# A change to a kernel

A Trainium2 kernel in Tile. Each change is traced through the code before it is run; then its result is given, and at the end why.

## The inputs

From the reference program:

~~~python
D_MODEL = 2048
BATCH = 1
SEQ = 256
DEPTH = 1
DEC_BATCH = 8
DEC_SEQ = 1
PAST_LEN = 2048
PAGE_SIZE = 128
POOL_WIDTH = D_MODEL // 4
POOL_WINDOWS = (2, 4, 8, 16)
POOL_GROUPS = len(POOL_WINDOWS)
POOL_GROUP_DIM = POOL_WIDTH // POOL_GROUPS
POOL_BUF = max(POOL_WINDOWS) - 1
LRU_WIDTH = D_MODEL // 2
LRU_BLOCKS = 8
LRU_BLOCK_DIM = LRU_WIDTH // LRU_BLOCKS
LRU_CONV = 4
LRU_C = 8.0
CONF_WIDTH = D_MODEL // 4
CONF_CONV = 31
D_FF = 4 * D_MODEL
N_BRANCH = 3
IN_COLS = POOL_WIDTH + 2 * LRU_WIDTH + 2 * CONF_WIDTH
EPS = 1e-6
kernel_name = "hybrid_pool_rglru_conformer_step"
~~~

The reference program's inputs, by name, type and shape:

~~~text
x_prompt: float32 [1, 256, 2048]
x_sample: float32 [8, 1, 2048]
state_pool: float32 [1, 8, 15, 512]
state_lru_conv: float32 [1, 8, 3, 1024]
state_lru_h: float32 [1, 8, 1024]
state_conf_conv: float32 [1, 8, 30, 512]
g_mix: float32 [1, 2048]
w_in: float32 [1, 2048, 3584]
w_pool_grp: float32 [1, 4, 128, 128]
pool_scale: float32 [1, 512]
w_pool_br: float32 [1, 512, 2048]
w_lru_conv: float32 [1, 4, 1024]
b_lru_conv: float32 [1, 1024]
w_lru_a: float32 [1, 8, 128, 128]
b_lru_a: float32 [1, 1024]
w_lru_x: float32 [1, 8, 128, 128]
b_lru_x: float32 [1, 1024]
lru_lambda: float32 [1, 1024]
w_lru_br: float32 [1, 1024, 2048]
w_conf_conv: float32 [1, 31, 512]
b_conf_conv: float32 [1, 512]
g_conf: float32 [1, 512]
b_conf: float32 [1, 512]
w_conf_br: float32 [1, 512, 2048]
w_gate: float32 [1, 2048, 6144]
b_gate: float32 [1, 6144]
w_out: float32 [1, 2048, 2048]
g_mlp: float32 [1, 2048]
w_up: float32 [1, 2048, 8192]
w_down: float32 [1, 8192, 2048]
g_final: float32 [2048]
~~~

## The kernel

This version passes the check below.

~~~python
from contextlib import ExitStack
import numpy as np
import concourse.bass as bass
import concourse.tile as tile
from concourse import mybir
from concourse._compat import with_exitstack
F32 = mybir.dt.float32
F32R = mybir.dt.float32r
AF = mybir.ActivationFunctionType
ALU = mybir.AluOpType
AX = mybir.AxisListType
P = 128
D = 2048
TP = 256
TS = 8
N = TP + TS
KD = D // P
EPS = 1e-6
GELU_C = 1.5957691216057308
GELU_K = 0.044715
_PARAMS = [("g_mix", 16), ("pool_scale", 4), ("w_lru_conv", 32), ("b_lru_conv", 8), ("b_lru_a", 8),
           ("b_lru_x", 8), ("lru_lambda", 8), ("w_conf_conv", 124), ("b_conf_conv", 4), ("g_conf", 4),
           ("b_conf", 4), ("b_gate", 48), ("g_mlp", 16), ("g_final", 16), ("count", 16)]
PCOL, _at = {}, 0
for _n, _c in _PARAMS:
    PCOL[_n] = (_at, _at + _c)
    _at += _c
NPAR = _at
S_POOL, S_LC, S_CC, S_H = 0, 512, 768, 1760
S_IN = 1824
O_POOL, O_LC, O_CC, O_H = 1824, 1884, 1908, 2028
S_OUT = 2036
CH = 1024
NRAW = 6
NHI = 3
TAPS = 14
AHEAD = 2
def weight_plan():
    plan = []
    def dense(name, k, m):
        plan.append(("dense", name, k, m))
    for m in (1, 2, 6, 5):
        dense("w_in", 16, m)
    plan.append(("lru", None, 0, 0))
    for m in (0, 3, 4):
        dense("w_in", 16, m)
    for g in (0, 1):
        for br in range(3):
            dense("w_gate", 16, br * 4 + g)
            if (g, br) == (0, 0):
                plan.append(("grp", None, 0, 0))
    for g in range(4):
        if g >= 2:
            for br in range(3):
                dense("w_gate", 16, br * 4 + g)
        dense("w_pool_br", 4, g)
        dense("w_lru_br", 8, g)
        dense("w_conf_br", 4, g)
    for m in range(4):
        dense("w_out", 16, m)
    for q in range(4):
        for m in range(4):
            dense("w_up", 16, q * 4 + m)
        for m in range(4):
            plan.append(("dense", "w_down", (q * 16, 16), m))
    return plan
@with_exitstack
def hybrid_step(ctx: ExitStack, tc: tile.TileContext, x_in, par_in, st_in, wall, y_out, st_out):
    nc = tc.nc
    cpool = ctx.enter_context(tc.tile_pool(name="cpool", bufs=1))
    psum = ctx.enter_context(tc.tile_pool(name="psum", bufs=8, space=bass.MemoryType.PSUM))
    ctx.enter_context(tc.manual_schedule())
    def f(ap):
        return ap.bitcast(F32)
    raw = cpool.tile([P, NRAW, CH], F32, name="raw")
    whi = cpool.tile([P, NHI, CH], F32R, name="whi")
    wlo = cpool.tile([P, NHI, CH], F32R, name="wlo")
    X = cpool.tile([P, KD, N], F32, name="X")
    A = cpool.tile([P, 32, N], F32R, name="A")
    B = [cpool.tile([P, 8, N], F32, name=f"tmp{i}", tag=f"B{i}") for i in range(4)]
    L = cpool.tile([P, 16, N], F32R, name="L")
    qtmp = cpool.tile([P, 16 * N], F32, name="qtmp", tag="Q")
    G = cpool.tile([P, 24, N], F32, name="G")
    par = cpool.tile([P, NPAR], F32, name="par")
    st = cpool.tile([P, S_OUT], F32, name="st")
    vext = cpool.tile([P, 4, 30 + TP], F32, name="vext")
    pext = cpool.tile([P, 4, 15 + TP], F32, name="pext")
    rstd = cpool.tile([P, N], F32, name="rstd")
    ones = cpool.tile([P, P], F32, name="ones")
    eps = cpool.tile([P, 1], F32, name="eps")
    sp = cpool.tile([P, 8], F32, name="sp")
    def pv(name, i=None, n=1):
        a, b = PCOL[name]
        return par[:, a:b] if i is None else par[:, a + i:a + i + n]
    def acc():
        return psum.tile([P, 512], F32, name="acc", tag="acc")
    Gf = G.rearrange("p a n -> p (a n)")
    done = set()
    plan = weight_plan()
    chunks = []
    for gi, (kind, name, k, m) in enumerate(plan):
        if kind == "dense":
            n = (k[1] if isinstance(k, tuple) else k) // 2
            chunks += [(gi, c, n) for c in range(n)]
        elif kind == "lru":
            chunks += [(gi, 0, 2), (gi, 1, 2)]
        else:
            chunks += [(gi, 0, 1), None]
    n_pairs = len(chunks) // 2
    def dma_pair(p):
        s = (2 * p) % NRAW
        if p >= n_pairs:
            return
        if p == 0:
            for j in range(4):
                nc.sync.dma_start(raw[:, s + j // 2, (j % 2) * 512:(j % 2 + 1) * 512],
                                  wall[p, :, j * 512:(j + 1) * 512])
                nc.sync.dma_start(X[:, 2 * j:2 * j + 2, :], x_in[:, 2 * j:2 * j + 2, :])
        elif chunks[2 * p + 1] is None:
            nc.sync.dma_start(raw[:, s, :512], wall[p, :, :512])
        else:
            nc.sync.dma_start(raw[:, s:s + 2, :], wall[p].rearrange("p (a c) -> p a c", a=2))
    def split(j):
        if j >= len(chunks) or chunks[j] is None:
            return
        r, h, lo = raw[:, j % NRAW, :], whi[:, j % NHI, :], wlo[:, j % NHI, :]
        size = 512 if j < 2 else CH
        end = 512 if plan[chunks[j][0]][0] == "grp" else CH
        for a in range(0, end, size):
            s = slice(a, min(end, a + size))
            nc.scalar.copy(h[:, s], r[:, s])
            nc.vector.tensor_tensor(lo[:, s], r[:, s], f(h[:, s]), op=ALU.subtract)
    def mm3(ps, whi_t, wlo_t, xh, xl, first, last):
        nc.tensor.matmul(ps[:, :N], whi_t, xh, start=first, stop=False)
        nc.tensor.matmul(ps[:, :N], whi_t, xl, start=False, stop=False)
        nc.tensor.matmul(ps[:, :N], wlo_t, xh, start=False, stop=last)
    queues = {"pool": [], "lru": [], "conf": [], "conf2": []}
    ready_at = dict.fromkeys(queues, 0)
    credit = {"act": 0.0, "dve": 0.0, "pool": 0.0}
    income = {"act": 1.5, "dve": 1.4, "pool": 2.6}
    now = [0]
    delayed = []
    def stage(q, eng, cost, fns, gap=1):
        queues[q].append([eng, cost, list(fns), gap])
    def need(q, flag):
        queues[q].append(flag)
    def mark(q, flag):
        stage(q, "none", 0.0, [lambda: done.add(flag)], 0)
    def later(n, fn):
        delayed.append((now[0] + n, fn))
    def run_bg():
        for item in [d for d in delayed if d[0] <= now[0]]:
            delayed.remove(item)
            item[1]()
        for e in credit:
            credit[e] = min(credit[e] + income[e], income[e])
        for q in ("pool", "conf", "conf2", "lru") if "b_term" in done else ("pool", "lru", "conf", "conf2"):
            todo = queues[q]
            while todo and ready_at[q] <= now[0]:
                if isinstance(todo[0], str):
                    if todo[0] not in done:
                        break
                    todo.pop(0)
                    continue
                eng, cost, fns, gap = todo[0]
                if eng != "none" and credit[eng] <= 0:
                    break
                fns.pop(0)()
                if eng != "none":
                    credit[eng] -= cost
                if not fns:
                    todo.pop(0)
                    ready_at[q] = now[0] + gap
    def spend(**kw):
        for e, c in kw.items():
            credit[e] -= c
    def inverse_root(dst, ps, scale, t):
        nc.scalar.activation(dst, ps, AF.Sqrt, bias=eps, scale=scale)
        nc.vector.reciprocal(dst, dst)
        nc.vector.tensor_scalar(t, ps, scale, EPS, op0=ALU.mult, op1=ALU.add)
        nc.vector.tensor_tensor(t, t, dst, op=ALU.mult)
        nc.vector.tensor_tensor(t, t, dst, op=ALU.mult)
        nc.vector.tensor_scalar(t, t, -0.5, 1.5, op0=ALU.mult, op1=ALU.add)
        nc.vector.tensor_tensor(dst, dst, t, op=ALU.mult)
    def rms_close(total):
        ps = acc()
        nc.tensor.matmul(ps[:, :N], ones, total, start=True, stop=True)
        inverse_root(rstd, ps[:, :N], 1.0, G[:, 19, :])
    def split_scaled(hi, lo, x, g):
        nc.scalar.activation(hi, x, AF.Copy, scale=g)
        nc.vector.scalar_tensor_tensor(lo, x, g, f(hi), op0=ALU.mult, op1=ALU.subtract)
    def split_plain(hi, lo, x):
        nc.scalar.copy(hi, x)
        nc.vector.tensor_tensor(lo, x, f(hi), op=ALU.subtract)
    nc.scalar.dma_start(par[:, :16], par_in[:, :16])
    dma_pair(0)
    nc.vector.memset(ones, 1.0 / D)
    nc.vector.memset(eps, EPS)
    dma_pair(1)
    nc.sync.dma_start(X[:, 8:12, :], x_in[:, 8:12, :])
    dma_pair(2)
    nc.sync.dma_start(X[:, 12:16, :], x_in[:, 12:16, :])
    nc.gpsimd.dma_start(par[:, 16:], par_in[:, 16:])
    nc.gpsimd.dma_start(st[:, :S_IN], st_in)
    el = B[0].rearrange("p a n -> p (a n)")[:, :8 * (TP + 3)].rearrange("p (a n) -> p a n", a=8)
    nc.gpsimd.memset(el[:, :, 0:3], 0.0)
    nc.gpsimd.memset(vext[:, :, 0:30], 0.0)
    nc.gpsimd.memset(pext[:, :, 0:15], 0.0)
    sq_tot = G[:, 20, :]
    def x_tile(k):
        split_scaled(A[:, k, :], A[:, 16 + k, :], X[:, k, :], pv("g_mix", k))
        t = sq_tot if k == 0 else G[:, 21 + k % 3, :]
        if k % 2:
            nc.scalar.activation(t, X[:, k, :], AF.Square)
        else:
            nc.gpsimd.tensor_tensor(t, X[:, k, :], X[:, k, :], op=ALU.mult)
        if k:
            nc.gpsimd.tensor_tensor(sq_tot, sq_tot, t, op=ALU.add)
    def softplus():
        sc = G[:, 17, :]
        t0, t1, t2, w = (sc[:, 8 * i:8 * i + 8] for i in range(4))
        lam = pv("lru_lambda")
        nc.scalar.activation(t0, lam, AF.Abs)
        nc.scalar.activation(w, t0, AF.Exp, scale=-1.0)
        nc.vector.tensor_scalar(t0, w, 2.0, None, op0=ALU.add)
        nc.vector.reciprocal(t1, t0)
        nc.vector.tensor_tensor(t0, w, t1, op=ALU.mult)
        nc.vector.tensor_tensor(t1, t0, t0, op=ALU.mult)
        terms = 10
        nc.vector.memset(t2, 2.0 / (2 * terms + 1))
        for i in range(terms - 1, -1, -1):
            nc.vector.tensor_tensor(t2, t2, t1, op=ALU.mult)
            nc.vector.tensor_scalar(t2, t2, 2.0 / (2 * i + 1), None, op0=ALU.add)
        nc.vector.tensor_tensor(t2, t2, t0, op=ALU.mult)
        nc.vector.tensor_scalar(t0, lam, -1.0, 0.0, op0=ALU.mult, op1=ALU.max)
        nc.vector.tensor_tensor(t2, t2, t0, op=ALU.add)
        nc.vector.tensor_scalar(sp, t2, 4.0, None, op0=ALU.mult)
    st_lc = st[:, S_LC:S_LC + 256].rearrange("p (c b k) -> p c b k", c=8, b=8)
    st_cc = st[:, S_CC:S_CC + 992].rearrange("p (c b k) -> p c b k", c=4, b=8)
    st_po = st[:, S_POOL:S_POOL + 512].rearrange("p (c b k) -> p c b k", c=4, b=8)
    st_h = st[:, S_H:S_H + 64].rearrange("p (c b) -> p c b", c=8)
    XC = G[:, 0:8, :]
    W = 15 + TP
    H, GEL, RA, TM = B
    def two(c):
        return slice(2 * c, 2 * c + 2)
    def lru_x_evac(ct, ps):
        nc.vector.tensor_tensor(el[:, ct, 3:], ps[:, :TP], rstd[:, :TP], op=ALU.mult)
        nc.vector.tensor_tensor(st_lc[:, ct, :, 3], ps[:, TP:N], rstd[:, TP:], op=ALU.mult)
        spend(dve=0.5)
    def lru_conv(cts):
        w0 = PCOL["w_lru_conv"][0]
        def first(ct):
            w = w0 + 4 * ct + 3
            nc.scalar.activation(XC[:, ct, :TP], el[:, ct, 3:], AF.Identity, bias=pv("b_lru_conv", ct),
                                 scale=par[:, w:w + 1])
        def tap(ct, k):
            w = w0 + 4 * ct + k
            nc.vector.scalar_tensor_tensor(XC[:, ct, :TP], el[:, ct, k:k + TP], par[:, w:w + 1], XC[:, ct, :TP],
                                           op0=ALU.mult, op1=ALU.add)
        stage("lru", "act", 0.4, [lambda ct=ct: first(ct) for ct in cts])
        stage("lru", "dve", 0.34, [lambda ct=ct, k=k: tap(ct, k) for ct in cts for k in range(3)], 0)
    def lru_conv_sample():
        tmp = Gf[:, 8 * N:8 * N + 256].rearrange("p (c b k) -> p c b k", c=8, b=8)
        xs = XC[:, :, TP:N]
        def products():
            wb = pv("w_lru_conv").rearrange("p (c k) -> p c k", c=8)[:, :, None, :].to_broadcast([P, 8, 8, 4])
            nc.gpsimd.tensor_tensor(tmp, st_lc, wb, op=ALU.mult)
            nc.gpsimd.tensor_copy(st[:, O_LC:O_LC + 24].rearrange("p (c k) -> p c k", c=8), el[:, :, TP:TP + 3])
        def sums():
            nc.vector.tensor_reduce(xs, tmp, op=ALU.add, axis=AX.X)
            nc.vector.tensor_tensor(xs, xs, pv("b_lru_conv")[:, :, None].to_broadcast([P, 8, 8]), op=ALU.add)
        stage("lru", "pool", 1.0, [products])
        stage("lru", "dve", 0.5, [sums])
    def stage_split(q, n, hi, lo, x, gap=1):
        stage(q, "act", 0.55, [lambda i=i: nc.scalar.copy(hi(i), x(i)) for i in range(n)])
        stage(q, "dve", 0.62, [lambda i=i: nc.vector.tensor_tensor(lo(i), x(i), f(hi(i)), op=ALU.subtract)
                               for i in range(n)], gap)
    def lo_two(t, at=8):
        return lambda c: t[:, at + 2 * c:at + 2 * c + 2, :]
    def hi_two(t):
        return lambda c: t[:, 2 * c:2 * c + 2, :]
    def lru_gate_mm(ct, c, j):
        hi, lo = whi[:, c % NHI, :], wlo[:, c % NHI, :]
        out = []
        for t in range(2):
            s = slice((2 * j + t) * P, (2 * j + t + 1) * P)
            ps = acc()
            mm3(ps, hi[:, s], lo[:, s], L[:, ct, :], L[:, 8 + ct, :], True, True)
            out.append(ps)
        nc.scalar.activation(RA[:, ct, :], out[0][:, :N], AF.Sigmoid, bias=pv("b_lru_a", ct))
        nc.scalar.activation(TM[:, ct, :], out[1][:, :N], AF.Sigmoid, bias=pv("b_lru_x", ct))
        nc.gpsimd.tensor_tensor(XC[:, ct, :], XC[:, ct, :], TM[:, ct, :], op=ALU.mult)
        spend(act=0.8, pool=0.7)
    def lru_tail():
        def tanh(ct):
            nc.scalar.activation(TM[:, ct, :], RA[:, ct, :], AF.Tanh, scale=sp[:, ct:ct + 1])
        def root(c):
            nc.scalar.activation(TM[:, two(c), :], TM[:, two(c), :], AF.Sqrt, scale=4.0)
        def a_of(c):
            nc.vector.tensor_scalar(RA[:, two(c), :], RA[:, two(c), :], 2.0, -1.0, op0=ALU.mult, op1=ALU.add)
        def times(c, t):
            nc.gpsimd.tensor_tensor(TM[:, two(c), :], TM[:, two(c), :], t[:, two(c), :], op=ALU.mult)
        def scan(ct):
            nc.vector.tensor_tensor_scan(H[:, ct, :TP], RA[:, ct, :TP], TM[:, ct, :TP], 0.0,
                                         op0=ALU.mult, op1=ALU.add)
        def sample():
            hs = H[:, :, TP:N]
            nc.gpsimd.tensor_tensor(hs, RA[:, :, TP:N], st_h, op=ALU.mult)
            nc.gpsimd.tensor_tensor(hs, hs, TM[:, :, TP:N], op=ALU.add)
            nc.gpsimd.tensor_copy(st_h, hs)
            nc.gpsimd.tensor_copy(st[:, O_H:O_H + 8], H[:, :, TP - 1])
        stage("lru", "act", 0.4, [lambda ct=ct: tanh(ct) for ct in range(8)])
        stage("lru", "pool", 0.1, [lambda: nc.gpsimd.memset(TM[:, :, 0:1], 1.0)])
        stage("lru", "act", 0.55, [lambda c=c: nc.scalar.activation(RA[:, two(c), :], TM[:, two(c), :], AF.Copy, bias=1.0)
                                   for c in range(4)], 0)
        stage("lru", "act", 0.55, [lambda c=c: root(c) for c in range(4)], 0)
        stage("lru", "dve", 1.7, [lambda ct=ct: nc.vector.reciprocal(RA[:, ct, :], RA[:, ct, :]) for ct in range(8)])
        stage("lru", "pool", 1.26, [lambda c=c: times(c, RA) for c in range(4)])
        stage("lru", "pool", 1.26, [lambda c=c: times(c, XC) for c in range(4)], 0)
        mark("lru", "b_term")
        stage("lru", "dve", 0.35, [lambda c=c: a_of(c) for c in range(4)])
        stage("lru", "dve", 0.6, [lambda ct=ct: scan(ct) for ct in range(8)])
        stage("lru", "pool", 1.0, [sample])
    def gel_evac(ct, ps):
        nc.vector.tensor_tensor(GEL[:, ct, :], ps[:, :N], rstd, op=ALU.mult)
        spend(dve=0.4)
    def gelu(c0):
        cs = (c0, c0 + 1)
        def times(c, dst, t):
            nc.gpsimd.tensor_tensor(dst[:, two(c), :], dst[:, two(c), :], t[:, two(c), :], op=ALU.mult)
        def act(c, src, func, **kw):
            nc.scalar.activation(RA[:, two(c), :], src[:, two(c), :], func, **kw)
        stage("lru", "act", 0.55, [lambda c=c: act(c, GEL, AF.Square) for c in cs], 0)
        stage("lru", "act", 0.55, [lambda c=c: act(c, RA, AF.Copy, bias=1.0, scale=GELU_K) for c in cs])
        stage("lru", "pool", 1.26, [lambda c=c: times(c, RA, GEL) for c in cs])
        stage("lru", "act", 0.55, [lambda c=c: act(c, RA, AF.Sigmoid, scale=GELU_C) for c in cs])
        stage("lru", "pool", 1.26, [lambda c=c: times(c, GEL, RA) for c in cs])
        stage("lru", "pool", 1.26, [lambda c=c: times(c, GEL, H) for c in cs])
        mark("lru", ("gelu", c0))
    CT = G[:, 12:16, :]
    SG = G[:, 16:20, :]
    VC = G[:, 20:24, :]
    def cb_evac(ct, ps):
        nc.vector.tensor_tensor(SG[:, ct, :], ps[:, :N], rstd, op=ALU.mult)
        spend(dve=0.4)
        def rest():
            nc.scalar.activation(SG[:, ct, :], SG[:, ct, :], AF.Sigmoid)
            nc.gpsimd.tensor_tensor(SG[:, ct, :], SG[:, ct, :], rstd, op=ALU.mult)
            spend(act=0.4, pool=0.7)
        later(1 + ct // 2, rest)
    def ca_evac(ct, ps):
        nc.vector.tensor_tensor(vext[:, ct, 30:], ps[:, :TP], SG[:, ct, :TP], op=ALU.mult)
        nc.vector.tensor_tensor(st_cc[:, ct, :, 30], ps[:, TP:N], SG[:, ct, TP:], op=ALU.mult)
        spend(dve=0.5)
    def conf():
        wc = PCOL["w_conf_conv"][0]
        g4 = range(4)
        def start(ct):
            nc.scalar.activation(VC[:, ct, :TP], vext[:, ct, 30:], AF.Identity, bias=pv("b_conf_conv", ct),
                                 scale=par[:, wc + 31 * ct + 30:wc + 31 * ct + 31])
        def tap(ct, k):
            w = wc + 31 * ct + k
            nc.vector.scalar_tensor_tensor(VC[:, ct, :TP], vext[:, ct, k:k + TP], par[:, w:w + 1], VC[:, ct, :TP],
                                           op0=ALU.mult, op1=ALU.add)
        def product(ct, k, dst):
            w = wc + 31 * ct + k
            nc.scalar.activation(dst[:, ct, :TP], vext[:, ct, k:k + TP], AF.Copy, scale=par[:, w:w + 1])
        def gather(dst, src, ct):
            nc.gpsimd.tensor_tensor(dst[:, ct, :TP], dst[:, ct, :TP], src[:, ct, :TP], op=ALU.add)
        tmp = qtmp[:, 7 * W:7 * W + 992].rearrange("p (c b k) -> p c b k", c=4, b=8)
        vs = VC[:, :, TP:N]
        def products():
            wb = pv("w_conf_conv").rearrange("p (c k) -> p c k", c=4)[:, :, None, :].to_broadcast([P, 4, 8, 31])
            nc.gpsimd.tensor_tensor(tmp, st_cc, wb, op=ALU.mult)
            nc.gpsimd.tensor_copy(st[:, O_CC:O_CC + 120].rearrange("p (c k) -> p c k", c=4), vext[:, :, TP:TP + 30])
        def sums():
            nc.vector.tensor_reduce(vs, tmp, op=ALU.add, axis=AX.X)
            nc.vector.tensor_tensor(vs, vs, pv("b_conf_conv")[:, :, None].to_broadcast([P, 4, 8]), op=ALU.add)
        def total(src):
            nc.gpsimd.tensor_tensor(CT[:, 0:2, :], src[:, 0:2, :], src[:, 2:4, :], op=ALU.add)
            nc.gpsimd.tensor_tensor(CT[:, 0, :], CT[:, 0, :], CT[:, 1, :], op=ALU.add)
        kept = []
        def ones_mm():
            kept.append(acc())
            nc.tensor.matmul(kept[-1][:, :N], ones, CT[:, 0, :], start=True, stop=True)
        def wide(i):
            return CT[:, i, None, :].to_broadcast([P, 2, N])
        def act(ct):
            nc.scalar.activation(SG[:, ct, :], VC[:, ct, :], AF.Sigmoid, bias=pv("b_conf", ct), scale=pv("g_conf", ct))
        def affine(ct):
            nc.vector.tensor_scalar(VC[:, ct, :], VC[:, ct, :], pv("g_conf", ct), pv("b_conf", ct),
                                    op0=ALU.mult, op1=ALU.add)
        def mul(ct):
            nc.gpsimd.tensor_tensor(VC[:, ct, :], VC[:, ct, :], SG[:, ct, :], op=ALU.mult)
        q = "conf"
        stage(q, "pool", 2.6, [products])
        stage(q, "act", 0.4, [lambda ct=ct: start(ct) for ct in g4])
        stage(q, "dve", 1.3, [sums])
        mark(q, "conf rows")
        stage(q, "dve", 0.34, [lambda ct=ct, k=k: tap(ct, k) for ct in g4 for k in range(TAPS)])
        for k in range(TAPS, 30):
            dst = SG if k == TAPS else CT
            stage("conf2", "act", 0.4, [lambda ct=ct, k=k, d=dst: product(ct, k, d) for ct in g4])
            if k > TAPS:
                stage("conf2", "pool", 0.7, [lambda ct=ct: gather(SG, CT, ct) for ct in g4], 0)
        mark("conf2", "conf2")
        need(q, "conf2")
        stage(q, "pool", 0.7, [lambda ct=ct: gather(VC, SG, ct) for ct in g4], 0)
        stage(q, "pool", 2.0, [lambda: total(VC)], 2)
        stage(q, "none", 0.0, [ones_mm])
        stage(q, "act", 0.4, [lambda: nc.scalar.activation(CT[:, 2, :], kept[0][:, :N], AF.Copy, scale=4.0)])
        stage(q, "dve", 0.62, [lambda c=c: nc.vector.tensor_tensor(VC[:, two(c), :], VC[:, two(c), :], wide(2),
                                                                   op=ALU.subtract) for c in range(2)])
        stage(q, "act", 0.55, [lambda c=c: nc.scalar.activation(SG[:, two(c), :], VC[:, two(c), :], AF.Square)
                               for c in range(2)])
        stage(q, "pool", 2.0, [lambda: total(SG)], 2)
        stage(q, "none", 0.0, [ones_mm])
        stage(q, "dve", 3.4, [lambda: inverse_root(CT[:, 3, :], kept[1][:, :N], 4.0, CT[:, 1, :])])
        stage(q, "dve", 0.62, [lambda c=c: nc.vector.tensor_tensor(VC[:, two(c), :], VC[:, two(c), :], wide(3),
                                                                   op=ALU.mult) for c in range(2)])
        mark(q, "normed")
        stage(q, "act", 0.45, [lambda ct=ct: act(ct) for ct in g4])
        stage(q, "dve", 0.3, [lambda ct=ct: affine(ct) for ct in g4])
        stage(q, "pool", 0.7, [lambda ct=ct: mul(ct) for ct in g4])
        mark(q, "swished")
        stage_split(q, 2, lambda c: Q(slice(4 + 2 * c, 6 + 2 * c)), lambda c: Q(slice(12 + 2 * c, 14 + 2 * c)),
                    lambda c: VC[:, 2 * c:2 * c + 2, :])
        mark(q, "conf")
    def pool_evac(gi, ps):
        nc.vector.tensor_tensor(pext[:, gi, 15:], ps[:, :TP], rstd[:, :TP], op=ALU.mult)
        nc.vector.tensor_tensor(st_po[:, gi, :, 15], ps[:, TP:N], rstd[:, TP:], op=ALU.mult)
        spend(dve=0.5)
    Sa = qtmp[:, 0:4 * W].rearrange("p (g n) -> p g n", g=4)
    Sb = qtmp[:, 4 * W:7 * W].rearrange("p (g n) -> p g n", g=3)
    DU = G[:, 8:12, :]
    q_at = []
    def Q(s):
        if not q_at:
            q_at.append(cpool.tile([P, 16, N], F32R, name="Q", tag="Q"))
        return q_at[0][:, s, :]
    def pooling():
        def part(i, g0):
            return (pext, Sa, Sb, Sa, Sb)[i][:, g0 - (i in (2, 4)):, :]
        def add(i):
            lo = 1 << i
            dst, src = part(i + 1, i), part(i, i)
            nc.gpsimd.tensor_tensor(dst[:, :, 2 * lo - 1:], src[:, :, 2 * lo - 1:], src[:, :, lo - 1:W - lo],
                                    op=ALU.add)
        def rows():
            nc.gpsimd.tensor_copy(st[:, O_POOL:O_POOL + 60].rearrange("p (c k) -> p c k", c=4),
                                  pext[:, :, TP:TP + 15])
        def diff(gi):
            w = 2 << gi
            s = part(gi + 1, gi)[:, 0, 15:]
            d = DU[:, gi, :]
            u = pext[:, gi, 15:]
            nc.vector.scalar_tensor_tensor(d[:, 16:TP], s[:, 16:], 1.0 / w, u[:, 16:], op0=ALU.mult, op1=ALU.subtract)
            nc.vector.scalar_tensor_tensor(s[:, :16], pv("count"), 1.0 / w, s[:, :16], op0=ALU.max, op1=ALU.mult)
            nc.vector.tensor_tensor(d[:, :16], s[:, :16], u[:, :16], op=ALU.subtract)
            us = st_po[:, gi, :, 15]
            nc.vector.tensor_reduce(d[:, TP:N], st_po[:, gi, :, 16 - w:], op=ALU.add, axis=AX.X)
            nc.vector.scalar_tensor_tensor(d[:, TP:N], d[:, TP:N], 1.0 / w, us, op0=ALU.mult, op1=ALU.subtract)
        stage("pool", "pool", 2.0, [lambda i=i: add(i) for i in range(4)])
        stage("pool", "pool", 0.3, [rows], 0)
        stage("pool", "dve", 0.8, [lambda gi=gi: diff(gi) for gi in range(4)])
        stage_split("pool", 2, lambda c: Q(slice(2 * c, 2 * c + 2)), lambda c: Q(slice(8 + 2 * c, 10 + 2 * c)), lambda c: DU[:, 2 * c:2 * c + 2, :])
        mark("pool", "pool")
    def grp_mm(c):
        assert {"pool", "conf rows"} <= done
        hi, lo = whi[:, c % NHI, :], wlo[:, c % NHI, :]
        for gi in range(4):
            s = slice(gi * P, (gi + 1) * P)
            ps = acc()
            mm3(ps, hi[:, s], lo[:, s], Q(gi), Q(8 + gi), True, True)
            nc.scalar.activation(DU[:, gi, :], ps[:, :N], AF.Copy, scale=pv("pool_scale", gi))
        stage_split("pool", 2, lambda c: Q(slice(2 * c, 2 * c + 2)), lambda c: Q(slice(8 + 2 * c, 10 + 2 * c)), lambda c: DU[:, 2 * c:2 * c + 2, :])
        mark("pool", "grp")
    M = []
    def bpart(k):
        return M[k // 8][:, k % 8, :], M[2 + k // 8][:, k % 8, :]
    def gate_evac(br, g, m, ps):
        assert "b_term" in done and ("grp" in done or (g, br) in ((0, 0), (0, 1)))
        assert g == 0 or {0: "normed", 1: "swished", 2: "conf"}[br] in done
        t = G[:, (g % 2) * 12 + br * 4 + m, :]
        nc.vector.tensor_tensor(t, ps[:, :N], rstd, op=ALU.mult)
        def rest():
            nc.scalar.activation(t, t, AF.Sigmoid, bias=pv("b_gate", br * 16 + g * 4 + m))
            spend(act=0.45)
        spend(dve=0.4)
        later(1 + m // 2, rest)
    def branch_evac(br, g, m, ps):
        assert {"grp", "lru", "conf"} <= done
        t = G[:, (g % 2) * 12 + br * 4 + m, :]
        k = g * 4 + m
        nc.vector.tensor_tensor(t, ps[:, :N], t, op=ALU.mult)
        spend(dve=0.4)
        if br:
            nc.gpsimd.tensor_tensor(t, t, G[:, (g % 2) * 12 + br * 4 - 4 + m, :], op=ALU.add)
            spend(pool=0.7)
        if br == 2:
            if not M:
                M.extend(cpool.tile([P, 8, N], F32R, name=f"mrg{i}", tag=f"B{i}") for i in range(4))
            hi, lo = bpart(k)
            later_split(hi, lo, t, 1)
    def later_split(hi, lo, x, n):
        def one():
            nc.scalar.copy(hi, x)
            spend(act=0.4)
        def other():
            nc.vector.tensor_tensor(lo, x, f(hi), op=ALU.subtract)
            spend(dve=0.35)
        later(n, one)
        later(n + 1, other)
    sq2 = G[:, 20, :]
    def out_evac(m, ps):
        nc.vector.tensor_tensor(X[:, m, :], X[:, m, :], ps[:, :N], op=ALU.add)
        spend(dve=0.4)
        def one():
            nc.scalar.activation(A[:, m, :], X[:, m, :], AF.Copy, scale=pv("g_mlp", m))
            square_add(m)
            spend(act=0.8)
        def other():
            nc.vector.scalar_tensor_tensor(A[:, 16 + m, :], X[:, m, :], pv("g_mlp", m), f(A[:, m, :]),
                                           op0=ALU.mult, op1=ALU.subtract)
            spend(dve=0.35)
        later(m % 4 // 2, one)
        later(m % 4 // 2 + 1, other)
        if m == KD - 1:
            later(4, lambda: rms_close(sq2))
    def square_add(m):
        t = sq2 if m == 0 else G[:, 21 + m % 3, :]
        nc.scalar.activation(t, X[:, m, :], AF.Square)
        if m:
            nc.gpsimd.tensor_tensor(sq2, sq2, t, op=ALU.add)
    def hid(q, k):
        if q % 2 == 0:
            return bpart(k)
        return L[:, k, :], Q(k)
    def up_evac(q, m, ps):
        hi, lo = hid(q, m)
        t = G[:, m % 8, :]
        nc.vector.scalar_tensor_tensor(t, ps[:, :N], 0.0, rstd, op0=ALU.max, op1=ALU.mult)
        spend(dve=0.4)
        def one():
            nc.scalar.activation(t, t, AF.Square)
            nc.scalar.copy(hi, t)
            spend(act=0.8)
        def other():
            nc.vector.tensor_tensor(lo, t, f(hi), op=ALU.subtract)
            spend(dve=0.35)
        later(1 + m % 4 // 2, one)
        later(2 + m % 4 // 2, other)
    def down_evac(q, m, ps):
        nc.vector.tensor_tensor(X[:, m, :], X[:, m, :], ps[:, :N], op=ALU.add)
        spend(dve=0.4)
        if q == 3:
            def rest():
                square_add(m)
                nc.scalar.activation(X[:, m, :], X[:, m, :], AF.Copy, scale=pv("g_final", m))
            later(0, rest)
    def group(gi):
        kind, name, k, m = plan[gi]
        if name == "w_in":
            def rhs(i):
                return A[:, i, :], A[:, 16 + i, :]
            fn = {0: pool_evac, 1: lru_x_evac, 2: lambda c, p: lru_x_evac(4 + c, p), 3: gel_evac,
                  4: lambda c, p: gel_evac(4 + c, p), 5: ca_evac, 6: cb_evac}[m]
            return rhs, fn
        if name == "w_gate":
            return (lambda i: (A[:, i, :], A[:, 16 + i, :])), (lambda c, p: gate_evac(m // 4, m % 4, c, p))
        if name == "w_pool_br":
            return (lambda i: (Q(i), Q(8 + i))), (lambda c, p: branch_evac(0, m, c, p))
        if name == "w_lru_br":
            return (lambda i: (L[:, i, :], L[:, 8 + i, :])), (lambda c, p: branch_evac(1, m, c, p))
        if name == "w_conf_br":
            return (lambda i: (Q(4 + i), Q(12 + i))), (lambda c, p: branch_evac(2, m, c, p))
        if name == "w_out":
            return bpart, (lambda c, p: out_evac(m * 4 + c, p))
        if name == "w_up":
            return (lambda i: (A[:, i, :], A[:, 16 + i, :])), (lambda c, p: up_evac(m // 4, (m % 4) * 4 + c, p))
        q = k[0] // 16
        return (lambda i: hid(q, i)), (lambda c, p: down_evac(q, m * 4 + c, p))
    def after(gi):
        kind, name, k, m = plan[gi]
        if name == "w_in":
            if m in (1, 2):
                lru_conv(range(4 * m - 4, 4 * m))
                if m == 2:
                    lru_conv_sample()
                    stage_split("lru", 4, hi_two(L), lo_two(L), lambda c: XC[:, 2 * c:2 * c + 2, :])
                    mark("lru", "xc")
            elif m == 5:
                conf()
            elif m == 0:
                pooling()
            elif m in (3, 4):
                gelu(2 * (m - 3))
                if m == 4:
                    need("lru", "pool")
                    stage_split("lru", 4, hi_two(L), lo_two(L), lambda c: GEL[:, 2 * c:2 * c + 2, :])
                    mark("lru", "lru")
    for j in range(AHEAD):
        x_tile(2 * j)
        split(j)
        x_tile(2 * j + 1)
    dma_pair(3)
    pss = None
    for i, ch in enumerate(chunks):
        now[0] = i
        split(i + AHEAD)
        if i == 0:
            softplus()
        if i < 6:
            x_tile(2 * i + 4)
            x_tile(2 * i + 5)
        if i == 6:
            rms_close(sq_tot)
        if ch is not None:
            gi, c, n = ch
            kind = plan[gi][0]
            hi, lo = whi[:, i % NHI, :], wlo[:, i % NHI, :]
            if kind == "dense":
                rhs, fn = group(gi)
                if c == 0:
                    pss = [acc() for _ in range(4)]
                for kt in range(2):
                    xh, xl = rhs(2 * c + kt)
                    for m in range(4):
                        s = slice(kt * 512 + m * P, kt * 512 + (m + 1) * P)
                        mm3(pss[m], hi[:, s], lo[:, s], xh, xl, c == 0 and kt == 0, c == n - 1 and kt == 1)
                if c == n - 1:
                    for m in range(4):
                        fn(m, pss[m])
                    after(gi)
            elif kind == "lru":
                for j in range(4):
                    lru_gate_mm(4 * c + j, i, j)
                if c == 1:
                    lru_tail()
            else:
                grp_mm(i)
        if i % 2 == 1:
            dma_pair((i + 7) // 2)
        run_bg()
    while delayed:
        now[0] += 1
        run_bg()
    assert not any(queues.values())
    nc.gpsimd.dma_start(st_out, st)
    rms_close(sq2)
    rb = rstd[:, None, :]
    for a, b, eng in ((0, 3, nc.vector), (3, 5, nc.gpsimd), (5, 8, nc.vector), (8, 10, nc.gpsimd), (10, 13, nc.vector),
                      (13, 16, nc.vector)):
        eng.tensor_tensor(X[:, a:b, :], X[:, a:b, :], rb.to_broadcast([P, b - a, N]), op=ALU.mult)
        (nc.sync if eng is nc.vector else nc.gpsimd).dma_start(y_out[:, a:b, :], X[:, a:b, :])
def _vec(a):
    return a.reshape(-1, P).T
def _taps(a):
    k, c = a.shape
    return a.reshape(k, c // P, P).transpose(2, 1, 0).reshape(P, -1)
def _rows(a, pad):
    b, r, c = a.shape
    out = np.zeros((P, c // P, b, r + pad), a.dtype)
    out[..., :r] = a.reshape(b, r, c // P, P).transpose(3, 2, 0, 1)
    return out.reshape(P, -1)
def _stream(w):
    plan = weight_plan()
    parts = []
    for kind, name, k, m in plan:
        if kind == "dense":
            k0, n = k if isinstance(k, tuple) else (0, k)
            a = w[name][k0 * P:(k0 + n) * P, m * 512:(m + 1) * 512]
            parts.append(a.reshape(n // 4, 4, P, 512).transpose(0, 2, 1, 3).reshape(n // 4, P, 2048))
        elif kind == "lru":
            a = np.stack([w["w_lru_a"], w["w_lru_x"]], 1)
            parts.append(a.reshape(16, P, P).transpose(1, 0, 2).reshape(1, P, 2048))
        else:
            a = np.zeros((1, P, 2048), w["w_pool_grp"].dtype)
            a[0, :, :512] = w["w_pool_grp"].transpose(1, 0, 2).reshape(P, 512)
            parts.append(a)
    return np.concatenate(parts, 0)
def kernel(**inputs):
    import concourse.bacc as _bacc
    from concourse.bass_utils import run_bass_kernel_spmd as _run
    a = {n: np.asarray(v) for n, v in inputs.items()}
    tok = np.concatenate([a["x_prompt"][0], a["x_sample"][:, 0]], 0)
    x = np.ascontiguousarray(tok.reshape(N, KD, P).transpose(2, 1, 0))
    count = np.array([1.0 / (t + 1) for t in range(16)], np.float32)
    par = []
    for n, _ in _PARAMS:
        if n == "count":
            par.append(np.broadcast_to(count, (P, 16)))
        elif n in ("w_lru_conv", "w_conf_conv"):
            par.append(_taps(a[n][0]))
        else:
            par.append(_vec(a[n].reshape(-1)))
    par = np.ascontiguousarray(np.concatenate(par, 1))
    st = np.ascontiguousarray(np.concatenate([
        _rows(a["state_pool"][0], 1), _rows(a["state_lru_conv"][0], 1), _rows(a["state_conf_conv"][0], 1),
        _rows(a["state_lru_h"][0][:, None, :], 0)], 1))
    wall = _stream({n: a[n][0] for n in ("w_in", "w_pool_grp", "w_pool_br", "w_lru_a", "w_lru_x", "w_lru_br",
                                         "w_conf_br", "w_gate", "w_out", "w_up", "w_down")})
    nc = _bacc.Bacc("TRN2", target_bir_lowering=False, num_devices=1)
    arrays = {"x_dram": x, "par_dram": par, "st_dram": st, "wall_dram": wall}
    args = [nc.dram_tensor(n, v.shape, mybir.dt.from_np(v.dtype), kind="ExternalInput").ap()
            for n, v in arrays.items()]
    args.append(nc.dram_tensor("y_dram", (P, KD, N), F32, kind="ExternalOutput").ap())
    args.append(nc.dram_tensor("so_dram", (P, S_OUT), F32, kind="ExternalOutput").ap())
    with tile.TileContext(nc) as tc:
        hybrid_step(tc, *args)
    r = _run(nc, [arrays], core_ids=[0])
    y, so = r.results[0]["y_dram"], r.results[0]["so_dram"]
    y = y.reshape(P, KD, N).transpose(2, 1, 0).reshape(N, D)
    yp = np.ascontiguousarray(y[:TP])[None]
    ys = np.ascontiguousarray(y[TP:])[:, None]
    def rows_s(at, c, k):
        v = so[:, at:at + c * TS * k].reshape(P, c, TS, k)[..., 1:]
        return np.ascontiguousarray(v.transpose(2, 3, 1, 0).reshape(1, TS, k - 1, c * P))
    def rows_p(at, c, k):
        v = so[:, at:at + c * k].reshape(P, c, k)
        return np.ascontiguousarray(v.transpose(2, 1, 0).reshape(1, 1, k, c * P))
    h_s = np.ascontiguousarray(so[:, S_H:S_H + 64].reshape(P, 8, TS).transpose(2, 1, 0).reshape(1, TS, 1024))
    h_p = np.ascontiguousarray(so[:, O_H:O_H + 8].T.reshape(1, 1, 1024))
    return (yp, ys, rows_p(O_POOL, 4, 15), rows_p(O_LC, 8, 3), h_p, rows_p(O_CC, 4, 30),
            rows_s(S_POOL, 4, 16), rows_s(S_LC, 8, 4), h_s, rows_s(S_CC, 4, 31))
~~~

## The check

Each version is built for the chip and then run in the instruction-level simulator with its race detector on. The run must end, and the outputs must be finite and agree with the reference within bounds. A version can fail by a data race, a semaphore race, a deadlock, NaN or inf, wrong values, a read of memory that it has not written, or a refusal by the build. The simulator fills memory that was never written with NaN and refuses most reads of bytes that still belong to an earlier tile. Tile gives a tile its slot at its first write; tiles of one tag take their slots in the order in which the code first writes them, while other ready work may be reordered; a deadlock over slots is found when the kernel is built.

## Change 1, to the kernel above

~~~diff
--- before.py
+++ after.py
@@ -33,6 +33,7 @@
 CH = 1024
 NRAW = 6
 NHI = 3
+WARM = 8
 TAPS = 14
 AHEAD = 2
 def weight_plan():
@@ -89,6 +90,7 @@
     ones = cpool.tile([P, P], F32, name="ones")
     eps = cpool.tile([P, 1], F32, name="eps")
     sp = cpool.tile([P, 8], F32, name="sp")
+    gfin = cpool.tile([P, KD], F32, name="gfin")
     def pv(name, i=None, n=1):
         a, b = PCOL[name]
         return par[:, a:b] if i is None else par[:, a + i:a + i + n]
@@ -111,25 +113,23 @@
         s = (2 * p) % NRAW
         if p >= n_pairs:
             return
-        if p == 0:
-            for j in range(4):
-                nc.sync.dma_start(raw[:, s + j // 2, (j % 2) * 512:(j % 2 + 1) * 512],
-                                  wall[p, :, j * 512:(j + 1) * 512])
-                nc.sync.dma_start(X[:, 2 * j:2 * j + 2, :], x_in[:, 2 * j:2 * j + 2, :])
-        elif chunks[2 * p + 1] is None:
+        if chunks[2 * p + 1] is None:
             nc.sync.dma_start(raw[:, s, :512], wall[p, :, :512])
         else:
             nc.sync.dma_start(raw[:, s:s + 2, :], wall[p].rearrange("p (a c) -> p a c", a=2))
-    def split(j):
+    def dma_part(c, a, b):
+        nc.sync.dma_start(raw[:, c % NRAW, a:b], wall[c // 2, :, c % 2 * CH + a:c % 2 * CH + b])
+    def dma_x(a, b):
+        nc.sync.dma_start(X[:, a:b, :], x_in[:, a:b, :])
+    def split(j, half=None):
         if j >= len(chunks) or chunks[j] is None:
             return
         r, h, lo = raw[:, j % NRAW, :], whi[:, j % NHI, :], wlo[:, j % NHI, :]
-        size = 512 if j < 2 else CH
-        end = 512 if plan[chunks[j][0]][0] == "grp" else CH
-        for a in range(0, end, size):
-            s = slice(a, min(end, a + size))
-            nc.scalar.copy(h[:, s], r[:, s])
-            nc.vector.tensor_tensor(lo[:, s], r[:, s], f(h[:, s]), op=ALU.subtract)
+        s = slice(0, 512 if plan[chunks[j][0]][0] == "grp" else CH)
+        if half is not None:
+            s = slice(half * 512, half * 512 + 512)
+        nc.scalar.copy(h[:, s], r[:, s])
+        nc.vector.tensor_tensor(lo[:, s], r[:, s], f(h[:, s]), op=ALU.subtract)
     def mm3(ps, whi_t, wlo_t, xh, xl, first, last):
         nc.tensor.matmul(ps[:, :N], whi_t, xh, start=first, stop=False)
         nc.tensor.matmul(ps[:, :N], whi_t, xl, start=False, stop=False)
@@ -174,18 +174,20 @@
     def spend(**kw):
         for e, c in kw.items():
             credit[e] -= c
+    def root_seed(dst, ps, scale):
+        nc.scalar.activation(dst, ps, AF.Ln, bias=eps, scale=scale)
+        nc.scalar.activation(dst, dst, AF.Exp, scale=-0.5)
     def inverse_root(dst, ps, scale, t):
-        nc.scalar.activation(dst, ps, AF.Sqrt, bias=eps, scale=scale)
-        nc.vector.reciprocal(dst, dst)
-        nc.vector.tensor_scalar(t, ps, scale, EPS, op0=ALU.mult, op1=ALU.add)
-        nc.vector.tensor_tensor(t, t, dst, op=ALU.mult)
-        nc.vector.tensor_tensor(t, t, dst, op=ALU.mult)
-        nc.vector.tensor_scalar(t, t, -0.5, 1.5, op0=ALU.mult, op1=ALU.add)
+        root_seed(dst, ps, scale)
+        nc.vector.tensor_tensor(t, dst, dst, op=ALU.mult)
+        nc.vector.scalar_tensor_tensor(t, ps, EPS / scale, t, op0=ALU.add, op1=ALU.mult)
+        nc.vector.tensor_scalar(t, t, -0.5 * scale, 1.5, op0=ALU.mult, op1=ALU.add)
         nc.vector.tensor_tensor(dst, dst, t, op=ALU.mult)
     def rms_close(total):
         ps = acc()
         nc.tensor.matmul(ps[:, :N], ones, total, start=True, stop=True)
         inverse_root(rstd, ps[:, :N], 1.0, G[:, 19, :])
+        spend(dve=1.4, act=0.8)
     def split_scaled(hi, lo, x, g):
         nc.scalar.activation(hi, x, AF.Copy, scale=g)
         nc.vector.scalar_tensor_tensor(lo, x, g, f(hi), op0=ALU.mult, op1=ALU.subtract)
@@ -193,15 +195,21 @@
         nc.scalar.copy(hi, x)
         nc.vector.tensor_tensor(lo, x, f(hi), op=ALU.subtract)
     nc.scalar.dma_start(par[:, :16], par_in[:, :16])
-    dma_pair(0)
+    dma_part(0, 0, 512)
+    dma_x(0, 1)
+    dma_part(0, 512, CH)
+    dma_x(1, 2)
     nc.vector.memset(ones, 1.0 / D)
     nc.vector.memset(eps, EPS)
-    dma_pair(1)
-    nc.sync.dma_start(X[:, 8:12, :], x_in[:, 8:12, :])
-    dma_pair(2)
-    nc.sync.dma_start(X[:, 12:16, :], x_in[:, 12:16, :])
-    nc.gpsimd.dma_start(par[:, 16:], par_in[:, 16:])
-    nc.gpsimd.dma_start(st[:, :S_IN], st_in)
+    nc.scalar.copy(sp[:, 0:1], eps)
+    warm = acc()
+    for _ in range(WARM):
+        nc.tensor.matmul(warm[:, :P], ones, ones, start=True, stop=True)
+    for c in range(1, 6):
+        dma_part(c, 0, CH)
+        dma_x(2 * c, 2 * c + 2)
+    dma_x(12, 14)
+    dma_x(14, 16)
     el = B[0].rearrange("p a n -> p (a n)")[:, :8 * (TP + 3)].rearrange("p (a n) -> p a n", a=8)
     nc.gpsimd.memset(el[:, :, 0:3], 0.0)
     nc.gpsimd.memset(vext[:, :, 0:30], 0.0)
@@ -528,10 +536,10 @@
         later(m % 4 // 2 + 1, other)
         if m == KD - 1:
             later(4, lambda: rms_close(sq2))
-    def square_add(m):
+    def square_add(m, add=True):
         t = sq2 if m == 0 else G[:, 21 + m % 3, :]
         nc.scalar.activation(t, X[:, m, :], AF.Square)
-        if m:
+        if m and add:
             nc.gpsimd.tensor_tensor(sq2, sq2, t, op=ALU.add)
     def hid(q, k):
         if q % 2 == 0:
@@ -556,8 +564,8 @@
         spend(dve=0.4)
         if q == 3:
             def rest():
-                square_add(m)
-                nc.scalar.activation(X[:, m, :], X[:, m, :], AF.Copy, scale=pv("g_final", m))
+                square_add(m, m < KD - 2)
+                nc.scalar.activation(X[:, m, :], X[:, m, :], AF.Copy, scale=gfin[:, m:m + 1])
             later(0, rest)
     def group(gi):
         kind, name, k, m = plan[gi]
@@ -600,39 +608,57 @@
                     need("lru", "pool")
                     stage_split("lru", 4, hi_two(L), lo_two(L), lambda c: GEL[:, 2 * c:2 * c + 2, :])
                     mark("lru", "lru")
-    for j in range(AHEAD):
-        x_tile(2 * j)
-        split(j)
-        x_tile(2 * j + 1)
+    def tile_mm(i, c, kt, m, rhs, pss, stop):
+        s = slice(kt * 512 + m * P, kt * 512 + (m + 1) * P)
+        xh, xl = rhs(2 * c + kt)
+        mm3(pss[m], whi[:, i % NHI, s], wlo[:, i % NHI, s], xh, xl, c == 0 and kt == 0, stop)
+    x_tile(0)
+    split(0, 0)
+    x_tile(1)
+    split(0, 1)
+    x_tile(2)
+    split(1)
+    x_tile(3)
     dma_pair(3)
+    nc.sync.dma_start(par[:, 16:], par_in[:, 16:])
+    nc.sync.dma_start(st[:, :S_IN], st_in)
     pss = None
     for i, ch in enumerate(chunks):
         now[0] = i
         split(i + AHEAD)
-        if i == 0:
+        if i == 12:
             softplus()
+            nc.vector.tensor_scalar(gfin, pv("g_final"), -0.5, None, op0=ALU.mult)
         if i < 6:
             x_tile(2 * i + 4)
             x_tile(2 * i + 5)
-        if i == 6:
-            rms_close(sq_tot)
         if ch is not None:
             gi, c, n = ch
             kind = plan[gi][0]
-            hi, lo = whi[:, i % NHI, :], wlo[:, i % NHI, :]
             if kind == "dense":
                 rhs, fn = group(gi)
                 if c == 0:
                     pss = [acc() for _ in range(4)]
-                for kt in range(2):
-                    xh, xl = rhs(2 * c + kt)
+                last = i == len(chunks) - 1
+                if i < len(chunks) - 2:
+                    for kt in range(2):
+                        for m in range(4):
+                            tile_mm(i, c, kt, m, rhs, pss, c == n - 1 and kt == 1)
+                elif last:
                     for m in range(4):
-                        s = slice(kt * 512 + m * P, kt * 512 + (m + 1) * P)
-                        mm3(pss[m], hi[:, s], lo[:, s], xh, xl, c == 0 and kt == 0, c == n - 1 and kt == 1)
+                        for b in range(4):
+                            tile_mm(i - 1 + b // 2, c - 1 + b // 2, b % 2, m, rhs, pss, b == 3)
                 if c == n - 1:
-                    for m in range(4):
-                        fn(m, pss[m])
-                    after(gi)
+                    if gi == 0:
+                        first_evac = [lambda m=m, ps=pss[m], fn=fn: fn(m, ps) for m in range(4)]
+                        later(2, lambda: [e() for e in first_evac])
+                        later(2, lambda: after(0))
+                    else:
+                        for m in range(4):
+                            fn(m, pss[m])
+                        after(gi)
+                if i == 8:
+                    rms_close(sq_tot)
             elif kind == "lru":
                 for j in range(4):
                     lru_gate_mm(4 * c + j, i, j)
@@ -640,6 +666,8 @@
                     lru_tail()
             else:
                 grp_mm(i)
+        if i == 140:
+            nc.gpsimd.dma_start(st_out, st)
         if i % 2 == 1:
             dma_pair((i + 7) // 2)
         run_bg()
@@ -647,13 +675,20 @@
         now[0] += 1
         run_bg()
     assert not any(queues.values())
-    nc.gpsimd.dma_start(st_out, st)
-    rms_close(sq2)
-    rb = rstd[:, None, :]
-    for a, b, eng in ((0, 3, nc.vector), (3, 5, nc.gpsimd), (5, 8, nc.vector), (8, 10, nc.gpsimd), (10, 13, nc.vector),
-                      (13, 16, nc.vector)):
-        eng.tensor_tensor(X[:, a:b, :], X[:, a:b, :], rb.to_broadcast([P, b - a, N]), op=ALU.mult)
-        (nc.sync if eng is nc.vector else nc.gpsimd).dma_start(y_out[:, a:b, :], X[:, a:b, :])
+    ps = acc()
+    for k, t in enumerate((20, 21 + (KD - 2) % 3, 21 + (KD - 1) % 3)):
+        nc.tensor.matmul(ps[:, :N], ones, G[:, t, :], start=k == 0, stop=k == 2)
+    root_seed(rstd, ps[:, :N], 1.0)
+    t = G[:, 19, :]
+    nc.vector.tensor_tensor(t, rstd, rstd, op=ALU.mult)
+    nc.vector.scalar_tensor_tensor(t, ps[:, :N], EPS, t, op0=ALU.add, op1=ALU.mult)
+    nc.vector.scalar_tensor_tensor(rstd, t, -3.0, rstd, op0=ALU.add, op1=ALU.mult)
+    at = 0
+    for n in (1, 1, 2, 4, 4, 4):
+        s = slice(at, at + n)
+        nc.vector.tensor_tensor(X[:, s, :], X[:, s, :], rstd[:, None, :].to_broadcast([P, n, N]), op=ALU.mult)
+        nc.sync.dma_start(y_out[:, s, :], X[:, s, :])
+        at += n
 def _vec(a):
     return a.reshape(-1, P).T
 def _taps(a):
~~~

### Trace

1. The diff, hunk by hunk.
 - `WARM = 8`; `gfin` [128, 16] fp32 is a new SBUF tile (64 bytes per partition).
 - `dma_pair` loses its p == 0 branch; `dma_part` and `dma_x` are added; `split` gets a `half`.
 - `inverse_root` seeds with Ln and Exp and reorders its Newton step; `rms_close` gains a `spend`.
 - The opening loads are reordered, with a write of `sp[:, 0:1]` and eight warm matmuls into a new `acc` tile; `par[:, 16:]` and `st` loads move to the sync queue.
 - `square_add` gets `add`; the q == 3 `down_evac` scales by `gfin`.
 - The main loop gets `tile_mm`, `softplus` at i == 12, `rms_close(sq_tot)` at i == 8 instead of 6, a delayed first evacuation, joint handling of the last two chunks, and `st_out` at i == 140.
 - The tail forms the total with three matmuls and scales `X` on VectorE only.

2. Opening loads. `dma_part(c, 0, CH)` writes `raw` slot c from `wall[c // 2, :, c % 2 * CH + a: ...]`, which is the same half that `dma_pair` would place there. c = 0 arrives in two halves, and c = 1 to 5 fill slots 1 to 5. `dma_x` covers columns 0, 1, then 2:4 through 10:12, then 12:14 and 14:16, so all 16 are written. `dma_pair(3)` writes slots 0 and 1 (chunks 6, 7) after `split(0, 0)`, `split(0, 1)` and `split(1)` have been written, so the slot reuse is an ordinary write after read that Tile orders. At i = 1, `dma_pair(4)` writes slots 2 and 3 after `split(2)` (i = 0) and `split(3)` (i = 1). No missing writer here.

3. Parameters. Does anything read `par[:, 16:]` before its load is issued? `x_tile` uses `pv("g_mix", k)`, columns 0 to 15, loaded by the first scalar DMA. `softplus` and the write of `gfin` come at i = 12, after the sync load in the code. `gfin` is first read in the last down groups. `sp[:, 0:1]` gets eps and is rewritten whole by `softplus` before `tanh` reads it. These close.

4. Arithmetic of the root. The seed is exp(-0.5 ln(scale·ps + eps)). Then t = (ps + EPS/scale)·y², times -0.5·scale plus 1.5, which equals 1.5 - 0.5·(scale·ps + EPS)·y². That is the same Newton step. In `scalar_tensor_tensor(t, ps, EPS / scale, t, ...)` only one tensor input is in PSUM, which the Trainium skill's PSUM page permits on VectorE. In the tail rstd becomes (t - 3)·y, and `gfin` carries -0.5, so the product is y·(1.5 - 0.5t)·g. The sign and factor agree.

5. Tail total. `square_add(m, m < KD - 2)` skips the add for m = 14 and 15. Their squares lie in G rows 21 + 14 % 3 = 23 and 21 + 15 % 3 = 21, and the sum is in row 20. The loop reads rows 20, 23, 21 with start at k = 0 and stop at k = 2. Row 21 was m = 12's before, and that add precedes the rewrite. This agrees.

6. The last two chunks. The next to last chunk issues no matmul; the last one takes chunks i - 1 and i with `whi[:, i % NHI]`, NHI = 3. `split(i + AHEAD)` returns at once for j beyond the end, so neither slot is rewritten. The bank starts at c - 1 == 6, not 0, so start stays false, which is right for continuing a sum. The `fn` and `pss` names are those of the current group. Closes.

7. `st_out` at i == 140. Chunk counts: four w_in groups 0-31, lru 32-33, three w_in groups 34-57, gate 58-65, grp 66-67, five gates 68-107, g = 0 branches 108-115, g = 1 branches 116-123. `branch_evac` asserts `{"grp", "lru", "conf"} <= done`, first met at i = 109, and `sample` precedes the "lru" mark in its queue; `rows` and the conf `products` precede their marks too. All writes of `st` are therefore written earlier in the code.

8. The PSUM slots at the first groups. The pool has `bufs=8`, one tag `acc`, each tile [128, 512] fp32, one 2 KiB bank. Group 0 is w_in with 16 tiles of k, so n = 8 and its chunks are i = 0 to 7. Group 1 starts at i = 8. First writes in code order:
 - `warm`: 1 tile, no reader; free once its eight matmuls end.
 - i = 0: `pss` of group 0, 4 tiles.
 - i = 7, c == n - 1, gi == 0: the evacuation is put off by `later(2, lambda: [e() for e in first_evac])`, due at 7 + 2 = 9.
 - i = 8: c == 0, so `pss = [acc() for _ in range(4)]`, and the `tile_mm` loop over kt and m writes all 4.
 - still i = 8, after those matmuls: `rms_close(sq_tot)`, whose `ps = acc()` is first written by its ones matmul.

9. Does a slot come free for that last tile? At that point the 4 tiles of group 0 and the 4 of group 1 are live, 8 in all, even with `warm` released. The `rms_close` tile is the ninth. `run_bg` at the end of i = 8 has now = 8 and the item is due at 9, so it does not fire; the evacuation of group 0 is written at the end of i = 9. Group 1 is freed only by its evacuation at i = 15.

10. Could the evacuation of group 0 simply run earlier, being ready? It is `lru_x_evac`: `nc.vector.tensor_tensor(el[:, ct, 3:], ps[:, :TP], rstd[:, :TP], op=ALU.mult)`. It reads `rstd`, whose only writer so far is `inverse_root(rstd, ps[:, :N], ...)` inside that same `rms_close`. So: the ones matmul waits for a slot; a slot waits for group 0's evacuation; that waits for `rstd`; `rstd` waits for the ones matmul. Group 1's evacuation also reads `rstd`, and is behind as well. No reordering breaks this cycle.

11. Check against the version before: `rms_close` stood at i == 6, ahead of that chunk's matmuls, with only group 0's 4 tiles live, so a fifth was free, and `rstd` came ahead of the evacuation at i = 7. The moved call, after group 1's four first writes and with the evacuation held back, is what makes the count nine.

12. Weighing. The steps on loads, parameters, Newton step, tail sum, held slots of `whi` and `st_out` found nothing. The nine tiles in eight banks are certain on every schedule and are met at i = 8, while slots are given out at build. The forecast is a deadlock over PSUM slots, found when the kernel is built.

Verdict before the run: it deadlocks (chance of passing: 3 in 100).

### Result

The version deadlocked.

~~~text
DeadlockException: Deadlock detected!
Tile acc_434 (needed by I-435, InstMatmult from kernel.py::188) is waiting for a slot of tag 'acc' (without tag= or offset=, a tile's tag is its name) of pool 'psum' (bufs=8); all of that tag's slots are held by acc_150, acc_151, acc_152, acc_153, acc_406, acc_407, acc_408, acc_409.
If the tiles on a line above must be live at the same time, raise bufs= for their tag or give some of them another tag.
  line 745, in kernel: with tile.TileContext(nc) as tc:
~~~

## Trying a fix

Steps 8 to 10 found it: `acc_434` is the `rms_close(sq_tot)` tile, `acc_150` to `acc_153` are group 0's and `acc_406` to `acc_409` group 1's. `if i == 8:` set it off. The call must precede group 1's first writes; i == 7 keeps the delayed evacuation.

~~~diff
--- before.py
+++ after.py
@@ -658,5 +658,5 @@
                             fn(m, pss[m])
                         after(gi)
-                if i == 8:
+                if i == 7:
                     rms_close(sq_tot)
             elif kind == "lru":
~~~

At i == 7 only group 0's four tiles are live, so the ones matmul gets a fifth slot. At i == 8 group 1 finds three free; its fourth tile waits for the Newton step to finish reading, which needs nothing of group 1. `sq_tot` is complete at i == 5, and `rstd` still precedes the evacuation at i == 9. The remaining risk is a fault in the new root, tail or `st_out` code that the deadlock hid. Chance of passing: 88 in 100.

The patched version passed the check.

The run confirms that the cycle over `acc` slots is gone; the patched version was not run on a chip. The patch cures the fault. It gives up having group 1's first chunk ahead of the ones matmul; the call ahead of `pss = [acc() for _ in range(4)]` at i == 8 is another place. "must precede group 1's first writes" is too strong: ahead of the fourth would do. No hunk was tested alone.

## Why change 1 failed

The rule comes from the message and the code: a slot frees only when every access to its tile is done, so a tile that those accesses depend on has to get its slot before the tiles that wait for it hold all of the tag's slots. Before the change, `rms_close` at i == 6 was written ahead of that chunk's matmuls and of group 0's evacuation, with four accumulator tiles live.

On a chip. The build stops while the instructions are being ordered, so no program exists and nothing reaches a chip.

The trace in hindsight. Steps 8 to 10 decided it and hold: nine tiles for eight slots, with the evacuation due at 9 and `rstd` produced only behind the waiting tile. The message's holders match that count, with `warm` already released. Step 11 named correctly what protected the earlier version. The Newton step, the tail sum, the `whi` slots and `st_out` could not be tested by the failing version, which stopped in the build. The patched version keeps all of them and passed the check, which bears those steps out together, though none of them alone.

To carry over. When an evacuation is delayed or a statistic moved past the next group's first matmuls, count the live PSUM tiles of the tag at that point. Then check whether the evacuations that would free a slot read a result of the tile that is waiting.
